# A change to a kernel

A Trainium2 kernel in raw Bass. Each change is traced through the code before it is run; then its result is given, and at the end why.

## The inputs

From the reference program:

~~~python
D_MODEL = 1024
BATCH = 1
SEQ = 1024
DEPTH = 2
GRID_W = 64
CTX_LEN = 256
EPS = 1e-6
Q_BLOCK = 128
ROPE_THETA = 10000.0
F32 = jnp.float32
POOL_WINDOWS = (2, 4, 8, 16)
POOL_GROUP = D_MODEL // 8
POOL_WIDTH = POOL_GROUP * len(POOL_WINDOWS)
DIFF_HEADS = 4
DIFF_HEAD_DIM = 64
DIFF_V_DIM = 2 * DIFF_HEAD_DIM
DIFF_QK_WIDTH = DIFF_HEADS * 2 * DIFF_HEAD_DIM
DIFF_WIDTH = DIFF_HEADS * DIFF_V_DIM
AB_IN_WIDTH = POOL_WIDTH + 2 * DIFF_QK_WIDTH + DIFF_WIDTH
AB_OUT_WIDTH = POOL_WIDTH + DIFF_WIDTH
MLA_HEADS = 16
MLA_NOPE = 64
MLA_ROPE = 32
MLA_QK = MLA_NOPE + MLA_ROPE
MLA_V = 64
MLA_Q_RANK = 384
MLA_KV_RANK = 256
FFN_HIDDEN = -(-(8 * D_MODEL) // (3 * 256)) * 256
N_AB = (DEPTH + 1) // 2
N_MLA = DEPTH // 2
kernel_name = "hybrid_pool_diffattn_mla_prefix_dit"
~~~

The reference program's inputs, by name, type and shape:

~~~text
x: float32 [1, 1024, 1024]
c: float32 [1, 1024]
ctx: float32 [1, 256, 1024]
c_ctx: float32 [1024]
mod_w: float32 [2, 1024, 6144]
mod_b: float32 [2, 6144]
norm_mix_g: float32 [2, 1024]
norm_ffn_g: float32 [2, 1024]
ffn_w_gate: float32 [2, 1024, 2816]
ffn_w_up: float32 [2, 1024, 2816]
ffn_w_down: float32 [2, 2816, 1024]
ab_w_in: float32 [1, 1024, 2048]
ab_w_out: float32 [1, 1024, 1024]
pool_w: float32 [1, 4, 128, 128]
pool_scale: float32 [1, 512]
diff_q_norm_g: float32 [1, 64]
diff_k_norm_g: float32 [1, 64]
diff_lam_q1: float32 [1, 64]
diff_lam_k1: float32 [1, 64]
diff_lam_q2: float32 [1, 64]
diff_lam_k2: float32 [1, 64]
diff_subln_g: float32 [1, 128]
mla_w_dq: float32 [1, 1024, 384]
mla_q_lat_g: float32 [1, 384]
mla_w_uq: float32 [1, 384, 1536]
mla_w_dkv: float32 [1, 1024, 288]
mla_kv_lat_g: float32 [1, 256]
mla_w_ukv: float32 [1, 256, 2048]
mla_q_norm_g: float32 [1, 96]
mla_k_norm_g: float32 [1, 96]
mla_w_out: float32 [1, 1024, 1024]
~~~

## The kernel

This version passes the check below. Parts that the changes do not touch are left out, as marked.

~~~python
from contextlib import ExitStack
import numpy as np
import concourse.bass as bass
from concourse import mybir
F32 = mybir.dt.float32
F32R = mybir.dt.float32r
ALU = mybir.AluOpType
ACT = mybir.ActivationFunctionType
AX = mybir.AxisListType
D = 1024
KT = D // 128
LAT, CTX = 1024, 256
T = LAT + CTX
# ... lines 14 to 18 left out
HEADS1, NOPE, ROPE, VD1 = 16, 64, 32, 64
QK1 = NOPE + ROPE
Q_RANK, KV_RANK = 384, 256
# ... lines 22 to 26 left out
BANK = 512
CHUNKS = ((0, 512), (512, 512), (1024, 256))
RANGES = ((0, LAT, 0), (LAT, T, 1))
TT = T // 128
QT = LAT // 128
VEC = {}
def _vec_columns():
    at = 0
# ... lines 35 to 57 left out
class Env:
# ... lines 59 to 61 left out
    def sbuf(self, ctx):
        return lambda name, shape, dt: ctx.enter_context(self.nc.sbuf_tensor(name, shape, dt))
# ... lines 64 to 67 left out
        def sem(name):
            self.live.append(self.nc.alloc_semaphore(name=name))
            return self.live[-1]
# ... lines 71 to 100 left out
    at = 0
# ... lines 102 to 109 left out
def attention0(e, qs, ks, vs, P, p1, pt, o_sb, sq, tmp, ahi, alo, pooled, mixp, w_out):
    nc, S = e.nc, e.scratch
    N, PT, RING_P = 10 * HEADS0, 6, 6
# ... lines 113 to 115 left out
        sb, sem = e.phase(ctx)
# ... lines 117 to 123 left out
        M0, CB, M1, TB, OB = 0, 2 * BANK, 2 * BANK + 2 * CTX, 5 * BANK, 7 * BANK
# ... lines 125 to 168 left out
                def values(h):
                    if h >= 2:
                        sp.wait_ge(s["pv"], 21 * (h - 1))
                    sp.dma_start(vs[:, h % 2, :, :].rearrange("p t v -> p (t v)"), S["v0"][h, :, :]).then_inc(s[f"v{h % 2}"], 16)
# ... lines 173 to 229 left out
                def turn(u):
                    J, k = pair_of(u)
                    if k == 0:
                        pe.wait_ge(s["comb"], 2 * J + 2)
                    bank_free(("u", u))
                    for x, key in enumerate(PAIRS0[J % 5][k]):
                        for y in range(2):
                            at = tbank(("u", u)) + x * 256 + y * 128
                            last = nc.tensor.transpose(e.ps[:, at:at + 128], P[:, (2 * J + y) % RING_P, key * 128:(key + 1) * 128],
                                                       e.ident[:])
                    last.then_inc(s["turn"], 1)
# ... lines 241 to 380 left out
                    nc.vector.tensor_tensor(sq[:, h % 2, 256 * p:256 * p + 256], o, o, ALU.mult).then_inc(s["sq"], 1)
# ... lines 382 to 454 left out
    for at, a, n in POOL_SEGS:
        sp.dma_start(u[:, g, at:at + n], e.scratch["u0"][g, :, a:a + n]).then_inc(e.pool_in[g], 16)
def pool_mixer(e, ahi, alo, residual, x_dram, pooled, parts, weights):
# ... lines 458 to 461 left out
    with ExitStack() as ctx:
        sb, sem = e.phase(ctx)
# ... lines 464 to 468 left out
        with nc.Block() as block:
# ... lines 470 to 481 left out
            def _(dve):
# ... lines 483 to 491 left out
                for g, w in enumerate(WINDOWS):
# ... lines 493 to 499 left out
                    while m < w:
                        dst = parts[2 * (g % 2) + m.bit_length() % 2]
# ... lines 502 to 551 left out
def heads1(e, cqh, cql, ckh, ckl, krt, ssb, spare):
    nc, S = e.nc, e.scratch
    KQ, KK = Q_RANK // 128, KV_RANK // 128
    NQ = HEADS1 * QK1
    OUTS = 8
# ... lines 557 to 560 left out
        at, taken = taken, taken + n
        ap = spare[:, at:at + n]
        return ap if len(shape) == 1 else ap.rearrange("p (a b) -> p a b", b=shape[1])
    sq, ra, rb = view(NQ), view(HEADS1, ROPE), view(HEADS1, ROPE)
# ... lines 565 to 568 left out
    at = (TT + 1) * ROPE
    krot = e.squares[:, at:at + TT * ROPE].rearrange("p (t f) -> p t f", f=ROPE)
    with ExitStack() as ctx:
        sb, sem = e.phase(ctx)
        kn, wqh = sb("h1_kn", [128, 4, NQ], F32), sb("h1_wqh", [128, 3, KQ, BANK], F32R)
        wkh, wkl = sb("h1_wkh", [128, 4, KK, BANK], F32R), sb("h1_wkl", [128, 4, KK, BANK], F32R)
# ... lines 575 to 577 left out
        at = e.ahead_at + 16 * NQ
# ... lines 579 to 589 left out
        stored = [sem(f"h1_stored{x}") for x in range(OUTS)]
        vstored = [sem(f"h1_vstored{x}") for x in range(2)]
        QB, KB, VBANK, TB = 0, 3 * BANK, (5 * BANK, 2 * BANK), 6 * BANK
        WORDER = (("q", 0), ("k", 0), ("q", 1), ("k", 1), ("q", 2), ("k", 2), ("k", 3))
        def raw(x):
            kind, n = WORDER[x]
            rows = KQ if kind == "q" else KK
            return qn[:, x % 4, 0:rows * BANK].rearrange("p (k f) -> p k f", f=BANK)
        def weight(x, low):
            kind, n = WORDER[x]
            return ((wqh, wql), (wkh, wkl))[kind == "k"][low][:, n, :, :]
        def split_at(kind, n):
            return WORDER.index((kind, n)) + 1
        TURNS = 8 * 9
# ... lines 604 to 616 stand in the diff
            @block.sync
            def _(sp):
# ... lines 619 to 628 left out
                def store_turn(t, u):
# ... lines 630 to 656 stand in the diff
                nc.gpsimd.tensor_scalar(gr[:, 0, :], gr[:, 0, :], QK1 ** -0.5, 1.0, ALU.mult, ALU.mult).then_inc(s["tab"], 1)
                pool.wait_ge(s["tab"], 1)
                for x, (dst, n) in enumerate(((tq, QT), (tk, TT))):
                    nc.gpsimd.tensor_tensor(dst, tk[:, 0:n, :], gr[:, x:x + 1, :].broadcast_to([128, n, 2 * ROPE]),
# ... lines 661 to 695 left out
            def _(pe):
                def project(out, t, ch, cl, wh, wl, n, kt):
                    a = slice(t * 128, (t + 1) * 128)
                    return products(nc, out, [(ch[:, k, a], cl[:, k, a], wh[:, n, k, :], wl[:, n, k, :]) for k in range(kt)])
                def query(t, n):
                    if t == 0:
                        pe.wait_ge(s["wlo"], split_at("q", n))
                    elif n == 0:
                        pe.wait_ge(s["qs"], 2 * t)
                    if t and n == 2:
                        pe.wait_ge(s["vlo"], 2 * t)
                    project(e.ps[:, QB + n * BANK:QB + (n + 1) * BANK], t, cqh, cql, wqh, wql, n, KQ).then_inc(s["unitq"], 1)
# ... lines 708 to 716 stand in the diff
                    if n == 0 and t:
                        pe.wait_ge(s["vlo"], 2 * t - 1)
                    if n == 1:
                        pe.wait_ge(s["qs"], 2 * min(t + 1, QT))
                        if t >= QT:
                            pe.wait_ge(s["vlo"], 2 * t)
                    project(e.ps[:, VBANK[n]:VBANK[n] + BANK], t, ckh, ckl, wkh, wkl, 2 + n, KK).then_inc(s["unitv"], 1)
                def turn(t, u):
# ... lines 725 to 727 left out
                    which, g = turn_source(n)
# ... lines 729 to 734 left out
                    if n >= WIDE:
                        pe.wait_ge(s["qs"], 2 * QT)
                    bank = turn_bank(n)
                    for x in range(2):
                        for y in range(2):
                            at = bank + x * 256 + y * 128
                            hd = 2 * (n % 8) + x
# ... lines 742 to 763 stand in the diff
                    act.wait_ge(e.pre_w[x] if x < 2 else wfull[x], 16)
                    nc.scalar.activation(weight(x, 0), raw(x), ACT.Copy).then_inc(s["whi"], 1)
                def out(t, u):
                    n = turn_number(t, u)
                    if n is None or n % 2:
                        return
                    which, g = turn_source(n)
                    act.wait_ge(s["turn"], n + 1)
                    if n >= OUTS:
# ... lines 773 to 778 stand in the diff
                        act.wait_ge(s["ssk"], t)
                    nc.scalar.activation(sq[:, 0:NQ], e.ps[:, QB:QB + NQ], ACT.Square).then_inc(s["sqq"], 1)
                def square_k(t):
                    act.wait_ge(s["unitk"], 2 * t + 2)
                    if t < QT:
# ... lines 784 to 790 stand in the diff
                        act.wait_ge(s["rq"], t)
                    nc.scalar.activation(sdq, ssq, ACT.Sqrt, bias=epsq[:, t:t + 1], scale=1.0 / QK1).then_inc(s["sdq"], 1)
                def root_k(t):
                    act.wait_ge(s["ssk"], t + 1)
                    if t:
                        act.wait_ge(s["rk"], t)
                    nc.scalar.activation(sdk, ssk, ACT.Sqrt, bias=epsk[:, t:t + 1], scale=1.0 / QK1).then_inc(s["sdk"], 1)
                def value_high(t, n):
                    act.wait_ge(s["unitv"], 2 * t + n + 1)
                    if t:
                        act.wait_ge(vstored[n], 32 * t)
                    nc.scalar.activation(vh[:, n, :], e.ps[:, VBANK[n]:VBANK[n] + BANK], ACT.Copy, scale=rc[:, t:t + 1]).then_inc(s["vhi"], 1)
                for x in range(7):
                    split(x)
# ... lines 805 to 812 stand in the diff
                    if t < QT:
                        square_q(t)
                    out(t, 3)
# ... lines 816 to 829 stand in the diff
                    dve.wait_ge(s["whi"], x + 1)
                    nc.vector.tensor_tensor(weight(x, 1), raw(x), weight(x, 0).bitcast(F32), ALU.subtract).then_inc(s["wlo"], 1)
                def out(t, u):
                    n = turn_number(t, u)
                    if n is None or n % 2 == 0:
                        return
                    which, g = turn_source(n)
                    dve.wait_ge(s["turn"], n + 1)
                    if n >= OUTS:
                        dve.wait_ge(stored[n % OUTS], 16 * (n // OUTS))
                    nc.vector.tensor_scalar(turned(n), e.ps[0:QK1, turn_bank(n):turn_bank(n) + BANK],
                                            (qg, kg)[which == "k"][:, 0:1], None, ALU.mult).then_inc(s["out1"], 1)
# ... lines 842 to 849 left out
                def sum_k(t):
                    dve.wait_ge(s["sqk"], t + 1)
                    if t:
                        dve.wait_ge(s["sdk"], t)
                    nc.vector.tensor_reduce(ssk, sq[:, 0:2 * BANK].rearrange("p (h d) -> p h d", d=NOPE), AX.X, ALU.add)\
                      .then_inc(s["ssk"], 1)
                def scale_q(t, half):
# ... lines 857 to 865 left out
                    nc.vector.tensor_tensor(qn[:, t % 4, cols].rearrange("p (h d) -> p h d", d=QK1),
                                            e.ps[:, QB + cols.start:QB + cols.stop].rearrange("p (h d) -> p h d", d=QK1),
                                            rq[:, 8 * half:8 * half + 8].rearrange("p (h o) -> p h o", o=1)
                                            .broadcast_to([128, HEADS1 // 2, QK1]), ALU.mult).then_inc(s["qs"], 1)
                def scale_k(t):
                    dve.wait_ge(s["sdk"], t + 1)
                    if t >= 2:
                        dve.wait_ge(s["kr"], t - 1)
                        dve.wait_ge(s["ks"], t - 1)
                    nc.vector.reciprocal(rk[:, t % 2, :], sdk).then_inc(s["rk"], 1)
                    dve.wait_ge(s["rk"], t + 1)
                    nc.vector.tensor_scalar(rkr[:, t % 2, :], rk[:, t % 2, :], sw[:, t:t + 1], None, ALU.mult).then_inc(s["rkr"], 1)
# ... lines 878 to 884 stand in the diff
                    dve.wait_ge(s["vhi"], 2 * t + n + 1)
                    nc.vector.scalar_tensor_tensor(vl[:, n, :], e.ps[:, VBANK[n]:VBANK[n] + BANK], rc[:, t:t + 1], vh[:, n, :].bitcast(F32),
                                                   ALU.mult, ALU.subtract).then_inc(s["vlo"], 1)
# ... lines 888 to 890 left out
                nc.vector.tensor_scalar(wc, ssb[:, 0:TT], 1.0 / KV_RANK, EPS, ALU.mult, ALU.add).then_inc(s["pre"], 1)
                nc.vector.tensor_scalar(epsq, ssb[:, 16:16 + QT], 1.0 / Q_RANK, EPS, ALU.mult, ALU.add).then_inc(s["pre"], 1)
# ... lines 893 to 897 left out
                nc.vector.tensor_reduce(ssr, krb_sq(krt, sq), AX.X, ALU.add).then_inc(s["pre"], 1)
# ... lines 899 to 903 left out
                for x in range(7):
# ... lines 905 to 913 stand in the diff
                    if t < QT:
                        sum_q(t, 0)
                    out(t, 3)
                    if t < QT:
                        sum_q(t, 1)
                        scale_q(t, 0)
# ... lines 920 to 940 stand in the diff
        raw, rec, whole = sb("a1_raw", [128, LAT], F32), sb("a1_recip", [64, LAT], F32), sb("a1_whole", [128, LAT], F32)
# ... lines 942 to 957 stand in the diff
            def head(h, par, tiles, more=True):
                for kk in range(KS):
                    step(h, par, tiles, kk, more)
# ... lines 961 to 965 left out
        with nc.Block() as block:
            @block.sync
# ... lines 968 to 979 stand in the diff
                        sp.dma_start(vs[:, par, :, at:at + VD1].bitcast(F32),
                                     S["v1"][x, :, :, bass.ds(h * VD1, VD1)].rearrange("t p v -> p t v"))\
                          .then_inc(s[f"v{par}"], 16)
                def reciprocals(g):
# ... lines 984 to 986 left out
                    sp.dma_start(S["sum"].rearrange("o (p x) -> (o p) x", p=128), cols[:, :]).then_inc(s["row"], 16)
# ... lines 988 to 1001 stand in the diff
                for N in range(RING):
# ... lines 1003 to 1006 left out
            def _(pe):
                def aux(g, par, u, first=False):
                    bank = XB + (u % 2) * BANK
# ... lines 1010 to 1020 stand in the diff
                            pe.wait_ge(s["unit"], 1)
                    if not first:
                        pe.wait_ge(s["auxr"], g * AUX + u + 1)
                    elif u >= 4:
                        pe.wait_ge(s["auxr"], u - 1)
# ... lines 1026 to 1051 left out
                def value(h, par, kk, x):
# ... lines 1053 to 1065 left out
                def step(h, par, tiles, kk, more):
                    units = list(UNITS.get(kk, ())) if more else []
                    for x in range(2):
                        if kk < KS - 1:
                            scores(h, par, kk + 1, x)
                        elif more:
                            scores(h + 1, 1 - par, 0, x)
                        for u in units[x:x + 1]:
                            aux(h + 1, 1 - par, u)
                    value(h, par, kk, 0)
                    for u in units[2:]:
                        aux(h + 1, 1 - par, u)
                    value(h, par, kk, 1)
                for u in range(AUX):
                    aux(0, 0, u, True)
                pe.wait_ge(s["rows"], 8)
                for x in range(2):
                    scores(0, 0, 0, x)
                walk(pe, step)
            def place(buf, par, tile):
                return buf[64 * par:64 * par + 64, bass.ds(tile, 1), 0:LAT].rearrange("p o t -> p (o t)")
            @block.vector
            def _(dve):
                def read_aux(g, par, u, first=False):
# ... lines 1090 to 1097 left out
                    if u < 16:
                        nc.vector.tensor_reduce(top[:, q:q + 1, c], e.ps[:, bank:bank + BANK], AX.X, ALU.max).then_inc(s["auxr"], 1)
                    else:
                        nc.vector.tensor_reduce(top[:, q:q + 2, c], e.ps[:, bank:bank + BANK].rearrange("p (q k) -> p q k", k=CTX),
                                                AX.X, ALU.max).then_inc(s["auxr"], 1)
                    if u == MAXES - 1:
# ... lines 1104 to 1131 stand in the diff
                    nc.vector.reciprocal(cols[:, :], sums[:, :]).then_inc(s["cols"], 1)
                def recip_last(g, x):
                    if x == 0:
                        dve.wait_ge(s["raw"], g + 2)
                        dve.wait_ge(s["whole"], g + 1)
# ... lines 1137 to 1145 left out
                nc.vector.tensor_copy(ident[:], e.ident[:]).then_inc(s["unit"], 1)
# ... lines 1147 to 1156 left out
            def _(act):
                def step(h, par, tiles, kk, more):
                    k = h * KS + kk
                    for x in range(2):
                        act.wait_ge(s["st"], k * 2 + x + 1)
                        if x == 0:
                            act.wait_ge(s["pv"], k + 1)
                        c = slice(x * BANK, (x + 1) * BANK)
# ... lines 1165 to 1190 stand in the diff
                    nc.scalar.activation(raw[:, :], e.ps[:, OB:OB + LAT], ACT.Copy).then_inc(s["raw"], 1)
# ... lines 1192 to 1202 stand in the diff
            @block.gpsimd
            def _(pool):
                def step(h, par, tiles, kk, more):
                    k = h * KS + kk
                    for x in range(2):
                        pool.wait_ge(s["exp"], k * 4 + 2 * x + 2 + 8)
# ... lines 1209 to 1214 stand in the diff
                for par in range(2):
                    for dst, one in ((ks[QK1:QK1 + 1, par, 0, :], 1.0), (ks[QK1:QK1 + 1, par, 1, :], 0.0), (qs[QK1:QK1 + 1, par, 1, :], 0.0)):
                        nc.gpsimd.tensor_scalar(dst, zeros[:, 0:dst.shape[1]], one, 1.0, ALU.add, ALU.mult).then_inc(s["rows"], 1)
                    pool.wait_ge(s["rows"], 4 * par + 3)
# ... lines 1219 to 1227 stand in the diff
                    split_block(e, pool, mixp, 0, N, 1024)
def krb_sq(krt, sq):
    return sq[:, 0:TT * ROPE].rearrange("p (t f) -> p t f", f=ROPE)
def partial(nc, out, pairs, k0, k1):
# ... lines 1232 to 1237 left out
def mixer_ffn(e, name, stream, h, hi, lo, n_tok, w_out, w_ffn, layer, hidden, latents=None, out=None, mixp=None, split=0):
# ... lines 1239 to 1242 left out
    which = 2 * layer + 1
# ... lines 1244 to 1247 left out
    first = Piece(stream, slots(16, 4), 1)
# ... lines 1249 to 1254 left out
    UNITS = n * KT
    ST = 7 * BANK
    KV, KR, Q0 = 2, 2, 3
    with ExitStack() as ctx:
        sb, sem = e.phase(ctx)
# ... lines 1260 to 1264 left out
        if latents:
            sq, tmp = sb(f"{name}_sq", [128, 2, BANK], F32), sb(f"{name}_tmp", [128, 3, BANK], F32)
# ... lines 1267 to 1269 left out
            raw_row, whole = [vraw[:, 0, :]], vraw[:, 0, 0:BANK]
        else:
            at = -(-nc.sbuf_base // 32) * 32
            whole = sb(f"{name}_whole", [128, KT // 2, 6, BANK], F32)
# ... lines 1274 to 1276 left out
            sq, junk = whole[:, 2, 4:6, :], whole[:, 3, 4:6, :].rearrange(flat)
# ... lines 1278 to 1293 left out
        if latents:
            e.ahead = nc.alloc_sbuf_tensor_at("h1_qn", [128, 4, NQ1], F32, offset=e.ahead_at)
            t = {x: sem(f"{name}_t_{x}") for x in ("sq", "acc", "sum", "rms", "rstd", "bc", "tmp", "nhi", "nwhole", "lo0", "lo1",
                                                   "chunk", "lsq", "hi", "lo", "kr", "add", "lsum", "turn", "krt", "ss", "spill")}
            cqh, cql, ckh, ckl, krt, ssb = latents
# ... lines 1299 to 1304 left out
            TB = 6 * BANK
        else:
            stored = sem(f"{name}_stored")
# ... lines 1308 to 1366 left out
                def load(p, i, j, at):
                    load_block(e, sp, p, i, j, w_ffn[bass.ds(at, 1), :, :].rearrange("o p f -> p (o f)"))
# ... lines 1369 to 1462 left out
                    nc.gpsimd.tensor_tensor(wl[:, slot(pos), :], of, wh[:, slot(pos), :].bitcast(F32), ALU.subtract).then_inc(s["half"], 1)
# ... lines 1464 to 1705 left out
                def turn(c):
                    a, w = CHUNKS[c]
                    pe.wait_ge(t["kr"], c + 1)
                    if c:
                        pe.wait_ge(t["krt"], c)
                    for y in range(w // 128):
                        last = nc.tensor.transpose(e.ps[:, TB + y * 128:TB + (y + 1) * 128],
                                                   part[:, a + y * 128:a + (y + 1) * 128], e.ident[:])
                    last.then_inc(t["turn"], 1)
# ... lines 1715 to 1924 left out
                def recip(d, x):
                    y = part_tiles(x)
                    dve.wait_ge(d["rms"], x + 1)
                    nc.vector.reciprocal(rstd[:, y[0]:y[-1] + 1], rms[:, y[0]:y[-1] + 1]).then_inc(d["rstd"], 1)
# ... lines 1929 to 2162 left out
                def turned(c):
                    a, w = CHUNKS[c]
                    dve.wait_ge(t["turn"], c + 1)
                    src = e.ps[:, TB:TB + w].rearrange("p (t f) -> p t f", f=128)
                    nc.vector.tensor_copy(krt[:, a // 128:(a + w) // 128, :], src[:, :, 0:ROPE]).then_inc(t["krt"], 1)
# ... lines 2168 to 2204 left out
        e.nc.vector.scalar_tensor_tensor(junk, rows, 1.0, cond[c], ALU.mult, ALU.mult, accum_out=out[:, c:c + 1]).then_inc(done, 1)
def front(e, hi, lo, x, qs, ks):
    nc, S = e.nc, e.scratch
    V, K, Q, U = V0, K0, Q0_, U0
    PEMODS, FIRST, MODS, LATER, RAW = 8, 8, 16, 24, 2
    H = HEADS0
    with ExitStack() as ctx:
        sb, sem = e.phase(ctx)
# ... lines 2213 to 2220 left out
        whole = tmp[:, 3, :]
        at = -(-nc.sbuf_base // 32) * 32
        sq = sb("f_sq", [128, 2, 768], F32)
# ... lines 2224 to 2226 left out
        FOUTS = 5
# ... lines 2228 to 2245 left out
        stored = [sem(f"f_stored{y}") for y in range(FOUTS)]
# ... lines 2247 to 2249 left out
        UNITS = 3 * KT
# ... lines 2251 to 2288 left out
                def store_v(t):
                    slot = ordinal["v", t] % FOUTS
                    sp.wait_ge(s["vcopy"], t + 1)
                    dst = S["v0"].rearrange("h p (t v) -> t p h v", v=VD0)
                    for y in range(2):
                        sp.dma_start(dst[t, :, 2 * y:2 * y + 2, :], oh[:, slot, y * 256:y * 256 + 256].rearrange("p (h v) -> p h v", h=2)
                                     .bitcast(F32)).then_inc(stored[slot], 16)
                def store_turn(n):
                    j, u, slot = n % 10 // 2, n % 2, ordinal["t", n] % FOUTS
                    dst = S["k0" if n < 10 else "q0"]
                    sp.wait_ge(s["lo"], n + 1)
                    for y, buf in enumerate((oh, ol)):
                        sp.dma_start(dst[2 * u:2 * u + 2, y, :, 256 * j:256 * j + 256].rearrange("h p t -> p h t"),
                                     buf[:, slot, :].rearrange("p (h t) -> p h t", h=2).bitcast(F32))\
                          .then_inc(stored[slot], 16)
# ... lines 2304 to 2560 left out
                def value_high(t):
                    o = ordinal["v", t]
                    act.wait_ge(s["proj"], place[V, t] + 1)
                    if o >= FOUTS:
                        act.wait_ge(stored[o % FOUTS], 32 * (o // FOUTS))
                    nc.scalar.activation(oh[:, o % FOUTS, :].bitcast(F32), e.ps[:, bank(V, t):bank(V, t) + BANK], ACT.Copy).then_inc(s["vcopy"], 1)
# ... lines 2567 to 2674 left out
                def recip(c):
                    y = part_tiles(c)
                    dve.wait_ge(s["rms"], c + 1)
                    nc.vector.reciprocal(rstd[:, y[0]:y[-1] + 1], rms[:, y[0]:y[-1] + 1]).then_inc(s["rstd"], 1)
# ... lines 2679 to 2804 left out
def _walk0():
# ... lines 2806 to 2810 left out
    turns, outs, rows = {}, [], {}
# ... lines 2812 to 2837 left out
def program(nc, dram, out):
# ... lines 2839 to 2841 left out
    with top:
        sb = e.sbuf(top)
        def sem(name):
            return top.enter_context(nc.semaphore(name))
        e.scratch = {n: nc.dram_tensor("scratch_" + n, shape, dt, kind="Internal").ap() for n, shape, dt in (
# ... lines 2847 to 2850 left out
        e.ps = top.enter_context(nc.psum_tensor("ps", [128, 8 * BANK], F32))
# ... lines 2852 to 2854 left out
        e.mod = sb("mod", [128, DEPTH * 48, 2], F32)
# ... lines 2856 to 2861 stand in the diff
        e.raw_full = [sem(f"raw_full{i}") for i in range(4)]
        e.split_hi, e.split_done, e.w_used = sem("split_hi"), sem("split_done"), sem("w_used")
        def rings(ctx, slots=4, width=1024, split=True):
            new = e.sbuf(ctx)
            e.ahead_at = -(-nc.sbuf_base // 32) * 32 + 4 * AHEAD
# ... lines 2867 to 2883 left out
        ks = [at_left(f"a0_k{x}", 139264 - 30720 * x, [128, 2, 2, T], F32R) for x in range(2)]
        qs = [at_left(f"a0_q{x}", 159744 - 30720 * x, [128, 2, T], F32R) for x in range(2)]
        with ExitStack() as c:
# ... lines 2887 to 2889 left out
            lo = nc.alloc_sbuf_tensor_at("mix0_lo", [128, KT, T], F32R, offset=at)
            front(e, hi, lo, x, qs[0], ks[0])
        late = ExitStack()
        h = late.enter_context(nc.sbuf_tensor("residual0", [128, KT, T], F32, side="right"))
        at, size = nc.sbuf_top, 4 * LAT * Q_RANK // 128
# ... lines 2895 to 2900 stand in the diff
                hi, lo = acts(c2, "mixed0")
                P, p1 = at_left("a0_p", 0, [128, 6, T], F32), at_left("a0_p1", 30720, [128, T], F32)
                sq, vs = at_left("a0_sq", 194560, [128, 2, T], F32), at_left("a0_v", 61440, [128, 2, TT, VD0], F32)
                pt = at_left("a0_pt", 169984, [128, 6, BANK], F32)
                o_sb, tmp = at_left("a0_o", 182272, [128, 2, T], F32), at_left("a0_tmp", 192512, [128, 2, 256], F32)
                gated_at, ring_at = 102400, 102400 + 8 * T
# ... lines 2907 to 2925 left out
                ckh, ckl = hid[:, 0:2, :], hid[:, 2:4, :]
# ... lines 2927 to 2934 left out
        with ExitStack() as c:
            hi, lo = acts(c, "o1", LAT)
            ring_at = -(-nc.sbuf_base // 32) * 32
# ... lines 2938 to 3011 left out
    for name, key in (("mod_b", "mod_b"), ("mix_g", "norm_mix_g"), ("ffn_g", "norm_ffn_g"), ("pool_scale", "pool_scale"),
                      ("subln_g", "diff_subln_g"), ("qlat_g", "mla_q_lat_g"), ("kvlat_g", "mla_kv_lat_g")):
        put(name, _feature_major(A[key]))
    for name, key in (("q_g0", "diff_q_norm_g"), ("k_g0", "diff_k_norm_g")):
        put(name, np.tile(A[key][0], 2)[:, None])
    for name, key in (("q_g1", "mla_q_norm_g"), ("k_g1", "mla_k_norm_g")):
# ... lines 3018 to 3042 left out
~~~

## The check

Each version is built for the chip and then run in the instruction-level simulator with its race detector on. The run must end, and the outputs must be finite and agree with the reference within bounds. A version can fail by a data race, a semaphore race, a deadlock, NaN or inf, wrong values, a read of memory that it has not written, or a refusal by the build. The simulator fills memory that was never written with NaN and refuses most reads of bytes that still belong to an earlier tile.

## Change 1, to the kernel above

~~~diff
--- before.py
+++ after.py
@@ -604,13 +604,24 @@
         def turn_number(t, u):
             n = 8 * t + u - 20
             return n if 0 <= n < TURNS else None
+        def by_act(n):
+            return n >= TURNS - 16 and n % 2 == 0
         def turn_source(n):
             return ("k" if n >= 64 or n // 8 % 2 else "q"), n // 16
-        WIDE = 8 * QT - 20
+        WIDE, LAST = 8 * QT - 20, TURNS - 8
         def turned(n):
             return (even, odd)[n % 2][:, n // 2 % (OUTS // 2), :]
         def turn_bank(n):
-            return TB + n % 2 * BANK if n < WIDE else (TB, TB + BANK, QB, QB + BANK)[(n - WIDE) % 4]
+            if WIDE <= n < WIDE + 8 or n >= LAST:
+                return (TB, TB + BANK, QB, QB + BANK)[(n - WIDE) % 4]
+            return TB + n % 2 * BANK
+        def store(n):
+            which, g = turn_source(n)
+            u8 = n % 8
+            to = S[which + "1"][2 * u8:2 * u8 + 2, :, 256 * g:256 * g + 256].rearrange("h d t -> d h t")
+            return to, turned(n).rearrange("p (h t) -> p h t", h=2)
+        def key_bank(t):
+            return QB if t == TT - 1 else KB
         def turn_before(n):
             return max((m for m in range(n) if turn_bank(m) == turn_bank(n)), default=None)
         with nc.Block() as block:
@@ -630,27 +641,33 @@
                     n = turn_number(t, u)
                     if n is None:
                         return
-                    which, g = turn_source(n)
-                    dst = S[which + "1"]
+                    if by_act(n):
+                        return
                     sp.wait_ge(s[f"out{n % 2}"], n // 2 + 1)
-                    u8 = n % 8
-                    to = dst[2 * u8:2 * u8 + 2, :, 256 * g:256 * g + 256].rearrange("h d t -> d h t")
-                    sp.dma_start(to, turned(n).rearrange("p (h t) -> p h t", h=2)).then_inc(stored[n % OUTS], 16)
+                    sp.dma_start(*store(n)).then_inc(stored[n % OUTS], 16)
                 def store_v(t, half):
                     n = 2 * t + half
                     sp.wait_ge(s["vlo"], n + 1)
                     for x, buf in enumerate((vh, vl)):
                         sp.dma_start(S["v1"][x, t, :, half * BANK:(half + 1) * BANK], buf[:, n % 2, :].bitcast(F32))\
                           .then_inc(vstored[n % 2], 16)
-                for t in range(TT + 2):
+                def first_head():
+                    sp.wait_ge(stored[0], 16 * (TURNS // OUTS))
+                    sp.wait_ge(s["unitq"], 3 * QT)
+                    load_stage(e, sp, 0)
+                for t in range(TT - 1):
                     for u in range(8):
                         store_turn(t, u)
-                        if t < TT and u in (4, 6):
+                        if u in (4, 6):
                             store_v(t, u // 6)
-                for x in range(OUTS):
-                    sp.wait_ge(stored[x], 16 * (TURNS // OUTS))
-                for x in range(2):
-                    sp.wait_ge(vstored[x], 32 * TT)
+                for half in range(2):
+                    store_v(TT - 1, half)
+                for t in range(TT - 1, TT + 2):
+                    for u in range(8):
+                        store_turn(t, u)
+                        if turn_number(t, u) == LAST + 5:
+                            first_head()
+                e.stored, e.vstored = [(x, 16 * (TURNS // OUTS)) for x in stored], [(x, 32 * TT) for x in vstored]
             @block.gpsimd
             def _(pool):
                 pool.wait_ge(s["cons"], 32)
@@ -708,9 +725,13 @@
                 def key(t, n):
                     if t == 0:
                         pe.wait_ge(s["wlo"], split_at("k", n))
+                    elif n == 0 and t < TT - 1:
+                        pe.wait_ge(s["ks"], t)
                     elif n == 0:
-                        pe.wait_ge(s["ks"], t)
-                    project(e.ps[:, KB + n * BANK:KB + (n + 1) * BANK], t, ckh, ckl, wkh, wkl, n, KK).then_inc(s["unitk"], 1)
+                        pe.wait_ge(s["out0"], WIDE // 2 + 4)
+                        pe.wait_ge(s["out1"], WIDE // 2 + 4)
+                    at = key_bank(t) + n * BANK
+                    project(e.ps[:, at:at + BANK], t, ckh, ckl, wkh, wkl, n, KK).then_inc(s["unitk"], 1)
                 def value(t, n):
                     if t == 0:
                         pe.wait_ge(s["wlo"], split_at("k", 2 + n))
@@ -742,22 +763,26 @@
                             last = nc.tensor.transpose(e.ps[0:QK1, at:at + 128],
                                                        src[:, (2 * g + y) % 4, hd * QK1:(hd + 1) * QK1], e.ident[:])
                     last.then_inc(s["turn"], 1)
-                for t in range(TT + 2):
+                for t in range(TT - 1):
                     for n in range(3):
                         if t < QT:
                             query(t, n)
                         turn(t, n)
                     for n in range(2):
-                        if t < TT:
-                            key(t, n)
+                        key(t, n)
                         turn(t, 3 + n)
-                    if t < TT:
-                        value(t, 0)
+                    value(t, 0)
                     turn(t, 5)
                     turn(t, 6)
-                    if t < TT:
-                        value(t, 1)
+                    value(t, 1)
                     turn(t, 7)
+                for n in range(2):
+                    key(TT - 1, n)
+                for n in range(2):
+                    value(TT - 1, n)
+                for t in range(TT - 1, TT + 2):
+                    for u in range(8):
+                        turn(t, u)
             @block.scalar
             def _(act):
                 def split(x):
@@ -773,6 +798,9 @@
                         act.wait_ge(stored[n % OUTS], 16 * (n // OUTS))
                     nc.scalar.activation(turned(n), e.ps[0:QK1, turn_bank(n):turn_bank(n) + BANK],
                                          ACT.Copy, scale=(qg, kg)[which == "k"][:, 0:1]).then_inc(s["out0"], 1)
+                    if by_act(n):
+                        act.wait_ge(s["out0"], n // 2 + 1)
+                        act.dma_start(*store(n)).then_inc(stored[n % OUTS], 16)
                 def square_q(t):
                     act.wait_ge(s["unitq"], 3 * t + 3)
                     if t:
@@ -784,7 +812,8 @@
                         act.wait_ge(s["ssq"], 2 * t + 2)
                     else:
                         act.wait_ge(s["ssk"], t)
-                    nc.scalar.activation(sq[:, 0:2 * BANK], e.ps[:, KB:KB + 2 * BANK], ACT.Square).then_inc(s["sqk"], 1)
+                    at = key_bank(t)
+                    nc.scalar.activation(sq[:, 0:2 * BANK], e.ps[:, at:at + 2 * BANK], ACT.Square).then_inc(s["sqk"], 1)
                 def root_q(t):
                     act.wait_ge(s["ssq"], 2 * t + 2)
                     if t:
@@ -805,8 +834,8 @@
                 act.wait_ge(s["pre"], 5)
                 nc.scalar.activation(sw, wc, ACT.Sqrt).then_inc(s["sw"], 1)
                 act.wait_ge(s["rc"], 1)
-                for t in range(TT + 2):
-                    if 1 <= t <= TT:
+                for t in range(TT - 1):
+                    if t:
                         root_k(t - 1)
                     for u in range(3):
                         out(t, u)
@@ -816,14 +845,24 @@
                     if t < QT:
                         root_q(t)
                     out(t, 4)
-                    if t < TT:
-                        square_k(t)
-                        value_high(t, 0)
+                    square_k(t)
+                    value_high(t, 0)
                     out(t, 5)
                     out(t, 6)
-                    if t < TT:
-                        value_high(t, 1)
+                    value_high(t, 1)
                     out(t, 7)
+                root_k(TT - 2)
+                square_k(TT - 1)
+                for n in range(2):
+                    value_high(TT - 1, n)
+                for u in range(2):
+                    out(TT - 1, u)
+                root_k(TT - 1)
+                for u in range(2, 8):
+                    out(TT - 1, u)
+                for t in (TT, TT + 1):
+                    for u in range(8):
+                        out(t, u)
             @block.vector
             def _(dve):
                 def split(x):
@@ -878,7 +917,7 @@
                     if t >= 4:
                         dve.wait_ge(s["turn"], 16 * (t // 2) - 16)
                     nc.vector.tensor_tensor(kn[:, t % 4, :].rearrange("p (h d) -> p h d", d=QK1)[:, :, 0:NOPE],
-                                            e.ps[:, KB:KB + 2 * BANK].rearrange("p (h d) -> p h d", d=NOPE),
+                                            e.ps[:, key_bank(t):key_bank(t) + 2 * BANK].rearrange("p (h d) -> p h d", d=NOPE),
                                             rk[:, t % 2, :].rearrange("p (h o) -> p h o", o=1).broadcast_to([128, HEADS1, NOPE]),
                                             ALU.mult).then_inc(s["ks"], 1)
                 def value_low(t, n):
@@ -905,9 +944,9 @@
                     split(x)
                 dve.wait_ge(s["sw"], 1)
                 nc.vector.reciprocal(rc, sw).then_inc(s["rc"], 1)
-                for t in range(TT + 2):
+                for t in range(TT - 1):
                     out(t, 0)
-                    if 1 <= t <= TT:
+                    if t:
                         scale_k(t - 1)
                     out(t, 1)
                     out(t, 2)
@@ -920,21 +959,33 @@
                     out(t, 4)
                     if t < QT:
                         scale_q(t, 1)
-                    if t < TT:
-                        value_low(t, 0)
+                    value_low(t, 0)
                     out(t, 5)
-                    if t < TT:
-                        sum_k(t)
+                    sum_k(t)
                     out(t, 6)
-                    if t < TT:
-                        value_low(t, 1)
+                    value_low(t, 1)
                     out(t, 7)
+                scale_k(TT - 2)
+                sum_k(TT - 1)
+                for n in range(2):
+                    value_low(TT - 1, n)
+                for u in range(4):
+                    out(TT - 1, u)
+                scale_k(TT - 1)
+                for u in range(4, 8):
+                    out(TT - 1, u)
+                for t in (TT, TT + 1):
+                    for u in range(8):
+                        out(t, u)
+def load_stage(e, sp, h):
+    for name, at, n, done in (("k1", 0, T, e.stage_k), ("q1", T, LAT, e.stage_q)):
+        sp.dma_start(e.stage[0:QK1, at:at + n], e.scratch[name][bass.ds(h, 1), :, :].rearrange("o p t -> p (o t)")).then_inc(done, 16)
 def attention1(e, oh, ol, residual, mixp, w_out, ring_at):
     nc, S = e.nc, e.scratch
     with ExitStack() as ctx:
         sb, sem = e.phase(ctx)
-        qs = nc.alloc_sbuf_tensor_at("a1_q", [128, 2, 2, LAT], F32R, offset=ring_at)
-        ks = nc.alloc_sbuf_tensor_at("a1_k", [128, 2, 2, T], F32R, offset=ring_at + 16 * LAT)
+        ks = nc.alloc_sbuf_tensor_at("a1_k", [128, 2, 2, T], F32R, offset=ring_at)
+        qs = nc.alloc_sbuf_tensor_at("a1_q", [128, 2, 2, LAT], F32R, offset=ring_at + 16 * T)
         vs = sb("a1_v", [128, 2, TT, 3 * VD1], F32R)
         p = sb("a1_p", [128, 2, LAT], F32)
         ph, pl = sb("a1_ph", [128, 2, LAT], F32R), sb("a1_pl", [128, 2, LAT], F32R)
@@ -942,16 +993,18 @@
         top, neg = sb("a1_top", [128, QT, 3], F32), sb("a1_negmax", [128, QT], F32R)
         ident = sb("a1_ident", [128, 128], F32R)
         sums, cols = sb("a1_sums", [128, LAT // 128], F32), sb("a1_cols", [128, LAT // 128], F32)
-        s = {x: sem("a1_" + x) for x in ("unit", "zero", "k0", "k1", "q0", "q1", "qkhi", "qklo", "v0", "v1", "rows", "aux", "auxr", "neg", "st", "exp", "pl",
+        assert nc.sbuf_base <= e.stage_at
+        s = {x: sem("a1_" + x) for x in ("unit", "zero", "qkhi", "qklo", "v0", "v1", "rows", "aux", "auxr", "neg", "st", "exp", "pl",
                                          "pv", "raw", "sums", "cols", "row", "rec", "last", "whole", "ohi", "out", "x")}
         OB, XB = 4 * BANK, 6 * BANK
         KS, MAXES = TT, 20
         AUX = MAXES + 2
-        UNITS = {2: range(0, 4), 3: range(4, 7), 4: range(7, 10), 5: range(10, 13), 6: range(13, 16), 7: range(16, 20), 8: range(20, 22)}
-        def whole_keys(par, a, b):
-            return ks[0:QK1, par, 1, a:b].bitcast(F32)
-        def whole_queries(par, a, b):
-            return qs[0:QK1, par, 1, a:b].bitcast(F32)
+        UNITS = {0: range(0, 3), 1: range(3, 5), 2: range(5, 8), 3: range(8, 11), 4: range(11, 14), 5: range(14, 16), 6: range(16, 18),
+                 7: range(18, 20), 8: range(20, 22)}
+        def whole_keys(a, b):
+            return e.stage[0:QK1, a:b]
+        def whole_queries(a, b):
+            return e.stage[0:QK1, T + a:T + b]
         def unit(u):
             return (u // 2, u % 2) if u < 16 else (2 * (u - 16), 2)
         def walk(eng, step):
@@ -968,12 +1021,10 @@
             def _(sp):
                 free_at_start(sp, [(s["auxr"], 2), (s["exp"], 8), (s["pv"], 2), (s["raw"], 1),
                                    (s["whole"], 1), (s["ohi"], 1), (s["out"], 1), (s["neg"], 1)])
-                def load(h, par, first):
-                    if not first:
-                        sp.wait_ge(s["st"], h * 2 * KS - 2 * KS)
-                    sp.dma_start(whole_keys(par, 0, T), S["k1"][bass.ds(h, 1), :, :].rearrange("o p t -> p (o t)")).then_inc(s[f"k{par}"], 16)
-                    sp.dma_start(whole_queries(par, 0, LAT), S["q1"][bass.ds(h, 1), :, :].rearrange("o p t -> p (o t)"))\
-                      .then_inc(s[f"q{par}"], 16)
+                def keys_and_queries(h):
+                    sp.wait_ge(s["qklo"], h * 2)
+                    load_stage(e, sp, h)
+                def values(h, par, first=False):
                     if not first:
                         sp.wait_ge(s["pv"], h * KS - KS + 2)
                     for x, at in ((0, 0), (1, 2 * VD1)):
@@ -988,14 +1039,19 @@
                     sp.wait_ge(s["row"], g * 16 + 16)
                     sp.wait_ge(s["whole"], g + 1)
                     sp.dma_start(rec[:, :], S["sum"].broadcast_to([64, LAT])).then_inc(s["rec"], 16)
-                load(0, 0, True)
-                load(1, 1, True)
+                for x, n in (*e.vstored, *e.stored):
+                    sp.wait_ge(x, n)
+                values(0, 0, True)
+                values(1, 1, True)
+                keys_and_queries(1)
                 for k in range(KT):
                     sp.dma_start(residual[:, k, :], S["h"][k, :, :]).then_inc(s["x"], 16)
                 with each(sp, HEADS1 // 2 - 1) as i:
-                    load(i * 2 + 2, 0, False)
+                    keys_and_queries(i * 2 + 2)
+                    values(i * 2 + 2, 0)
                     reciprocals(i * 2)
-                    load(i * 2 + 3, 1, False)
+                    keys_and_queries(i * 2 + 3)
+                    values(i * 2 + 3, 1)
                     reciprocals(i * 2 + 1)
                 reciprocals(HEADS1 - 2)
                 sp.wait_ge(s["st"], 2 * KS * HEADS1)
@@ -1010,11 +1066,11 @@
                     if first:
                         bank = (XB, XB + BANK, OB, OB + BANK)[u % 4]
                     if u == 0:
-                        pe.wait_ge(s["qkhi"], g * 5 + 3)
+                        pe.wait_ge(s["qkhi"], g * 4 + 2)
                     if u == 8:
-                        pe.wait_ge(s["qkhi"], g * 5 + 4)
+                        pe.wait_ge(s["qkhi"], g * 4 + 3)
                     if u == 16:
-                        pe.wait_ge(s["qkhi"], g * 5 + 5)
+                        pe.wait_ge(s["qkhi"], g * 4 + 4)
                     if u == MAXES:
                         pe.wait_ge(s["neg"], g + 2)
                         if first:
@@ -1104,28 +1160,39 @@
                         dve.wait_ge(s["auxr"], g * AUX + MAXES + 2)
                         nc.vector.tensor_reduce(neg[:, :], top[:, :, :], AX.X, ALU.max, negate=True).then_inc(s["neg"], 1)
                 def step(h, par, tiles, kk, more):
-                    if tiles[1] is not None and kk == 1:
-                        recip(h - 1)
+                    if more and kk == 0:
+                        high_parts(h, h + 1, 1 - par)
                     if more:
                         for u in UNITS.get(kk, ()):
                             if u == 0:
                                 dve.wait_ge(s["neg"], h + 2)
                             read_aux(h + 1, 1 - par, u)
-                    if more and kk == 3:
+                    if more and kk == 0:
                         keys_low(h + 1, 1 - par)
-                    if more and kk == 5:
+                    if tiles[1] is not None and kk == 1:
+                        recip(h - 1)
+                    if more and kk == 1:
                         queries_low(h + 1, 1 - par)
-                    if tiles[1] is not None and kk == 6:
+                    if tiles[1] is not None and kk == 5:
                         dve.wait_ge(s["rec"], h * 16)
                         divide(h - 1, 1 - par)
-                    if tiles[1] is not None and kk == 9:
+                    if tiles[1] is not None and kk == 8:
                         low(h - 1, 1 - par, tiles[1])
+                def high_parts(h, g, par):
+                    if not isinstance(h, int) or h:
+                        dve.wait_ge(s["st"], h * 2 * KS)
+                    dve.wait_ge(e.stage_k, g * 16 + 16)
+                    nc.vector.tensor_copy(ks[0:QK1, par, 0, 0:LAT], whole_keys(0, LAT)).then_inc(s["qkhi"], 1)
+                    dve.wait_ge(e.stage_q, g * 16 + 16)
+                    for a in (0, BANK):
+                        nc.vector.tensor_copy(qs[0:QK1, par, 0, a:a + BANK], whole_queries(a, a + BANK)).then_inc(s["qkhi"], 1)
+                    nc.vector.tensor_copy(ks[0:QK1, par, 0, LAT:T], whole_keys(LAT, T)).then_inc(s["qkhi"], 1)
                 def keys_low(g, par):
-                    dve.wait_ge(s["qkhi"], g * 5 + 5)
-                    nc.vector.tensor_tensor(ks[0:QK1, par, 1, :], whole_keys(par, 0, T), ks[0:QK1, par, 0, :].bitcast(F32),
+                    dve.wait_ge(s["qkhi"], g * 4 + 4)
+                    nc.vector.tensor_tensor(ks[0:QK1, par, 1, :], whole_keys(0, T), ks[0:QK1, par, 0, :].bitcast(F32),
                                             ALU.subtract).then_inc(s["qklo"], 1)
                 def queries_low(g, par):
-                    nc.vector.tensor_tensor(qs[0:QK1, par, 1, :], whole_queries(par, 0, LAT), qs[0:QK1, par, 0, :].bitcast(F32),
+                    nc.vector.tensor_tensor(qs[0:QK1, par, 1, :], whole_queries(0, LAT), qs[0:QK1, par, 0, :].bitcast(F32),
                                             ALU.subtract).then_inc(s["qklo"], 1)
                 def recip(g):
                     dve.wait_ge(s["sums"], g * 16 + 16)
@@ -1165,26 +1232,10 @@
                         b = e.ps[:, (kk % 2) * 2 * BANK + x * BANK:(kk % 2) * 2 * BANK + (x + 1) * BANK]
                         nc.scalar.activation(ph[:, kk % 2, c], b, ACT.Exp).then_inc(s["exp"], 1)
                         nc.scalar.activation(p[:, kk % 2, c], b, ACT.Exp).then_inc(s["exp"], 1)
-                        if more and kk == 1:
-                            keys_high(h + 1, 1 - par, x * BANK, x * BANK + BANK)
-                            if x == 1:
-                                queries_high(h + 1, 1 - par, 0)
-                        if more and kk == 2 and x == 0:
-                            queries_high(h + 1, 1 - par, BANK)
-                    if more and kk == 3:
-                        keys_high(h + 1, 1 - par, LAT, T)
                     if kk == 0 and tiles[1] is not None:
                         copy_out(h - 1)
-                    if kk == 9 and tiles[1] is not None:
+                    if kk == 8 and tiles[1] is not None:
                         high(h - 1, 1 - par, tiles[1])
-                def keys_high(g, par, a, b):
-                    if a == 0:
-                        act.wait_ge(s[f"k{par}"], (g - par) * 8 + 16)
-                    nc.scalar.activation(ks[0:QK1, par, 0, a:b], whole_keys(par, a, b), ACT.Copy).then_inc(s["qkhi"], 1)
-                def queries_high(g, par, a):
-                    if a == 0:
-                        act.wait_ge(s[f"q{par}"], (g - par) * 8 + 16)
-                    nc.scalar.activation(qs[0:QK1, par, 0, a:a + BANK], whole_queries(par, a, a + BANK), ACT.Copy).then_inc(s["qkhi"], 1)
                 def copy_out(g):
                     act.wait_ge(s["pv"], g * KS + KS + 2)
                     act.wait_ge(s["whole"], g + 1)
@@ -1192,11 +1243,14 @@
                 def high(g, par, tile):
                     act.wait_ge(s["whole"], g + 2)
                     nc.scalar.activation(place(oh, par, tile), whole[64 * par:64 * par + 64, :], ACT.Copy).then_inc(s["ohi"], 1)
-                for x in range(2):
-                    keys_high(0, 0, x * BANK, x * BANK + BANK)
-                for x in range(2):
-                    queries_high(0, 0, x * BANK)
-                keys_high(0, 0, LAT, T)
+                for x, n in e.vstored:
+                    act.wait_ge(x, n)
+                act.wait_ge(e.stage_k, 16)
+                nc.scalar.activation(ks[0:QK1, 0, 0, 0:LAT], whole_keys(0, LAT), ACT.Copy).then_inc(s["qkhi"], 1)
+                act.wait_ge(e.stage_q, 16)
+                for a in (0, BANK):
+                    nc.scalar.activation(qs[0:QK1, 0, 0, a:a + BANK], whole_queries(a, a + BANK), ACT.Copy).then_inc(s["qkhi"], 1)
+                nc.scalar.activation(ks[0:QK1, 0, 0, LAT:T], whole_keys(LAT, T), ACT.Copy).then_inc(s["qkhi"], 1)
                 walk(act, step)
                 copy_out(HEADS1 - 1)
                 high(HEADS1 - 1, 1, HEADS1 // 2 - 1)
@@ -1209,6 +1263,8 @@
                         c = slice(x * BANK, (x + 1) * BANK)
                         nc.gpsimd.tensor_tensor(pl[:, kk % 2, c], p[:, kk % 2, c], ph[:, kk % 2, c].bitcast(F32),
                                                 ALU.subtract).then_inc(s["pl"], 1)
+                for x, n in e.stored:
+                    pool.wait_ge(x, n)
                 zeros = p[:].rearrange("p x t -> p (x t)")[QK1:QK1 + 1, :]
                 nc.gpsimd.memset(zeros, 0.0).then_inc(s["zero"], 1)
                 pool.wait_ge(s["zero"], 1)
@@ -1219,9 +1275,9 @@
                     nc.gpsimd.tensor_scalar(vs[:, par, :, VD1:2 * VD1], e.sel[:, 2:2 + VD1].rearrange("p (o v) -> p o v", o=1)
                                             .broadcast_to([128, TT, VD1]), 1.0, 1.0, ALU.mult, ALU.mult).then_inc(s["rows"], 1)
                     pool.wait_ge(s["rows"], 4 * par + 4)
-                pool.wait_ge(s["qkhi"], 5)
-                for whole, hi, lo in ((whole_keys(0, 0, T), ks[0:QK1, 0, 0, :], ks[0:QK1, 0, 1, :]),
-                                      (whole_queries(0, 0, LAT), qs[0:QK1, 0, 0, :], qs[0:QK1, 0, 1, :])):
+                pool.wait_ge(s["qkhi"], 4)
+                for whole, hi, lo in ((whole_keys(0, T), ks[0:QK1, 0, 0, :], ks[0:QK1, 0, 1, :]),
+                                      (whole_queries(0, LAT), qs[0:QK1, 0, 0, :], qs[0:QK1, 0, 1, :])):
                     nc.gpsimd.tensor_tensor(lo, whole, hi.bitcast(F32), ALU.subtract).then_inc(s["qklo"], 1)
                 walk(pool, step)
                 for N in range(RING):
@@ -2856,6 +2912,7 @@
         e.squares = sb("squares", [128, T], F32)
         e.gain = sb("gain", [128, 4, KT, 2], F32)
         e.consts, e.pre_k, e.pre_q = sem("consts"), sem("pre_k"), sem("pre_q")
+        e.stage_k, e.stage_q = sem("stage_k"), sem("stage_q")
         e.pre_w = [sem(f"pre_w{x}") for x in range(2)]
         e.pool_in = [sem(f"pool_in{g}") for g in range(len(WINDOWS))]
         e.pool_w, e.pool_edge, e.pool_zero = sem("pool_w"), sem("pool_edge"), sem("pool_zero")
@@ -2895,6 +2952,8 @@
         cqh, cql = (nc.alloc_sbuf_tensor_at(f"cq_{x}", [128, Q_RANK // 128, LAT], F32R, offset=at + y * size)
                     for y, x in enumerate(("hi", "lo")))
         spare = nc.alloc_sbuf_tensor_at("heads_spare", [128, 4096], F32, offset=at + 2 * size)
+        e.stage_at = at + size
+        e.stage = nc.alloc_sbuf_tensor_at("stage", [128, T + LAT], F32, offset=e.stage_at)
         with ExitStack() as c:
             hid = e.sbuf(c)("hidden0", [128, 4, T], F32R)
             with ExitStack() as c2:
~~~

### Trace

1. Hunks in order.
- heads1 helpers: `by_act`, `LAST` = 64, a new `turn_bank`, `store`, and `key_bank` (tile 9 goes to QB).
- heads1 sync: even stores from n = 56 leave SP, `first_head` is added, and the final store waits become lists in `e`.
- heads1 PE: key(9) waits on out0/out1, and the tail is reordered.
- heads1 ACT: stores for `by_act`, `key_bank` in `square_k`, tail reordered.
- heads1 DVE: `key_bank` in the ks scaling, tail reordered. `load_stage` is new.
- attention1 buffers: ks at ring_at, qs at ring_at + 16*T; raw keys and queries move to `e.stage`; semaphores k0..q1 go; an assert on `nc.sbuf_base`; UNITS start at 0.
- attention1 sync: one stage, gated by qklo; values load separately; residual loads stay at the start.
- PE: qkhi is 4 per head. DVE: `high_parts` is added. ACT: its high copies go except for head 0. Pool: waits on `e.stored`, qkhi 4.
- program: `stage_k`, `stage_q`, and `stage` [128, 2304] F32 at `at + size`.

2. Is tile 9's key bank free? WIDE = 44. Turns 44..51 use banks 6,7,0,1 and repeat; n = 51 is t=8, u=7. key(9,0) waits out0 >= 26 and out1 >= 26. Even turns 0..50 make 26, odd turns 1..51 make 26. Banks 0 and 1 are therefore drained. value(9,0) waits vlo 17 and value(9,1) waits vlo 18, the last readers of banks 5 and 2. These close.

3. Do the late turns overwrite tile 9's keys? Turns 52..63 use banks 6 and 7; 66, 67, 70, 71 use banks 0 and 1. Turn 64 is ("k", 4), which needs tiles 8 and 9. Its source wait is in omitted lines 729 to 734, so that one wait cannot be read. Parity of `turn_before` is kept: bank 6 passes 48 to 52, and bank 0 passes 50 to 66.

4. Can the tail hang? ACT: root_k(8) needs ssk 9, square_k(9) needs unitk 20 and ssk 9. DVE: scale_k(8) needs sdk 9, sum_k(9) needs sqk 10 and sdk 9. value_high(9) needs vstored 288, supplied by SP's loop through t=8. value_low needs vhi 19 and 20. ACT then does out 52, then root_k(9) with ssk 10 and rk 9. DVE's out 53 and 55 do not wait for sdk 10. No cycle among the printed waits.

5. Two queues increment stored[0]: is that a semaphore race? out(56) waits stored[0] >= 112, so SP's seventh store has landed before ACT issues the eighth. Out(64) waits 128. ACT waits out0 >= n//2+1 before its DMA. Ordered.

6. Does `first_head` read complete data? Heads 0 and 1 come from n%8 = 0: 0,8,...,64, nine stores on stored[0]. The wait is 16*(72//8) = 144. Head 0 is complete. The stage lies on cql: size = 4*1024*384//128 = 12288 bytes and the stage needs 2304*4 = 9216. unitq >= 24 ends all reads of cql. Closed, and spare begins at at + 24576.

7. attention1 counts. Head 0 has four ACT increments of qkhi; each later head has four from `high_parts`. PE waits g*4+2, +3, +4, matching keys 0..1023, first queries, and so on: order is keys, query 0, query 1, last keys. u=0 sees 2, u=8 sees 3, u=16 sees 4. `keys_and_queries(1)` waits qklo 2, both Pool subtractions. For h=2 it waits 4, both DVE subtractions of head 1. stage_k is waited g*16+16 with one load outstanding. Good.

8. Is `high_parts` early enough and late enough? For g = h+1 it waits st >= h*20, all score steps of head h-1, the last readers of that parity. PE issued those before its step for head h. DVE reads aux units in the same UNITS order. No cycle found.

9. Who else owns the stage's bytes during attention1? Residual0 is [128, 8, 1280] F32, 40960 bytes, on the right. at is `nc.sbuf_top` after it; cqh, cql and spare (12288+12288+16384 = 40960) cover it exactly. With the usable 208 KiB per partition that the Trainium skill's SBUF page gives, the top is 212992, at <= 172032 and the stage is 184320..193536 at the highest.

10. What must fit beside it? o1 hi and lo 65536; ks and qs 20480+16384 = 36864; vs 2*10*192*4 = 15360; p, ph, pl 24576; raw, rec, whole 12288 (recip's left-out companions aside). Sum 154624, before ident and the persistent tensors. The residual of attention1 receives `S["h"][k, :, :]` for 8 tiles, at least 8*1024*4 = 32768 bytes. 154624+32768 = 187392 exceeds 184320. Above the stage only 19456 bytes remain, too few for the residual.

11. So residual and stage cannot be disjoint under that top. If the residual is on the left, `assert nc.sbuf_base <= e.stage_at` fails. If it is on the right, as residual0 is, it spans 180224..212992 and contains the stage; the assert looks only at the left stack. Its allocation is in lines left out, so the side is not known. A top without the 16 KiB reserve, 229376, would put the stage at 200704 and leave room for a left residual; the printed text does not show that.

12. The right-side case, followed through. SP issues:
`keys_and_queries(1)`
`sp.dma_start(residual[:, k, :], S["h"][k, :, :]).then_inc(s["x"], 16)`
No wait stands between them. Slice k=1 starts at 180224+4096 = 184320, the first byte of the stage. The Trainium skill's DMA page says two DMAs on one queue are not ordered without a completion semaphore. Both write partitions 0..95 of the same bytes, and DVE's `whole_keys` copy waits only stage_k >= 32. Nothing orders it against the residual writes either. Later head loads would also destroy the residual.

13. Remaining places. ACT's first copies wait `e.vstored` and Pool and SP wait `e.stored`; the exact addresses of vh, vl, even and odd are left out. Engine operands are legal: SBUF copies on VectorE starting at partition 0, DMA from ACT.

14. Weighing. The heads1 tail and the counters close. The space sum is the fault: the stage is placed in the retired residual0 region while attention1 refills a residual that cannot avoid it with a 208 KiB partition. The likelier layout is the right side, giving unordered DMA writes at the start of attention1; the left side would give the assert instead. Doubt remains over the unseen allocation and the true top. The forecast is a data race on the stage.

Verdict before the run: it fails with a data race (chance of passing: 42 in 100).

### Result

The version failed with a semaphore race.

~~~text
SemaphoreRace: DVE (I-13643) increments semaphore 209:a1_auxr from 4 to 5 and is not ordered after PE (I-12326)'s wait for it >= 3, which can be met by SP (I-12130) (incremented it to 2) and also by this update: on hardware the wait may pass after either.
~~~

## Trying a fix

PE's wait is `pe.wait_ge(s["auxr"], u - 1)` at u = 4 of head 0. It counts SP's 2 from `free_at_start` and DVE's read of unit 0. The update from 4 to 5 is DVE's third read. Without SP's 2, three reads alone reach 3. Previously ACT's first copies waited for k0, whose load SP issued after `free_at_start`, so ACT, PE and DVE followed it. Change 1 replaced that wait with `act.wait_ge(e.stage_k, 16)`, met by `first_head` in heads1, before `free_at_start`. The other seven starting counts lost the same order. ACT must see all eight before its first qkhi increment, from which PE and DVE follow; waiting there keeps the early load, unlike waiting for the values.

~~~diff
--- before.py
+++ after.py
@@ -1000,4 +1000,6 @@
         KS, MAXES = TT, 20
         AUX = MAXES + 2
+        FREED = [(s["auxr"], 2), (s["exp"], 8), (s["pv"], 2), (s["raw"], 1),
+                 (s["whole"], 1), (s["ohi"], 1), (s["out"], 1), (s["neg"], 1)]
         UNITS = {0: range(0, 3), 1: range(3, 5), 2: range(5, 8), 3: range(8, 11), 4: range(11, 14), 5: range(14, 16), 6: range(16, 18),
                  7: range(18, 20), 8: range(20, 22)}
@@ -1020,6 +1022,5 @@
             @block.sync
             def _(sp):
-                free_at_start(sp, [(s["auxr"], 2), (s["exp"], 8), (s["pv"], 2), (s["raw"], 1),
-                                   (s["whole"], 1), (s["ohi"], 1), (s["out"], 1), (s["neg"], 1)])
+                free_at_start(sp, FREED)
                 def keys_and_queries(h):
                     sp.wait_ge(s["qklo"], h * 2)
@@ -1244,5 +1245,5 @@
                     act.wait_ge(s["whole"], g + 2)
                     nc.scalar.activation(place(oh, par, tile), whole[64 * par:64 * par + 64, :], ACT.Copy).then_inc(s["ohi"], 1)
-                for x, n in e.vstored:
+                for x, n in (*FREED, *e.vstored):
                     act.wait_ge(x, n)
                 act.wait_ge(e.stage_k, 16)
~~~

DVE's reads now follow ACT's qkhi copies through PE, and these follow SP's starting counts, so the third read is ordered after every increment that PE's wait counted. SP raises the counts before its own waits, so no cycle is visible. No buffer or count changes. The doubt is what the early stop hid: the residual loads that step 12 feared come later and may still overlap the stage, and the left-out part of the starting code is unread. Chance of passing: 66 in 100.

The patched version passed the check.

The run confirms that ACT's wait closes the race and answers the overlap doubt; the patch was not run on a chip. It is a cure with more order than the reported race needs. "ACT must see all eight" is too strict: seeing the credit of `a1_auxr` alone would order the reported update. "The other seven" overstates: the first `divide`, whose left-out lines should raise `whole`, still waits for `rec`, loaded after the credits.

## Why change 1 failed

By the rule behind the message, an update that can also meet a wait must be ordered after that wait or after the increments that the wait counted.

By the code's arithmetic only the checker objects: SP supplies at most 2, so the wait at u = 4 needs at least one DVE read, which frees the bank (`u % 4`) that it reuses. A late credit only delays PE. Not run on a chip.

The trace in hindsight. Step 7 counted `qkhi` as 2, 3 and 4 and ended "Good" without asking which chain the removed `act.wait_ge(s[f"k{par}"], ...)` had carried. Step 13 named ACT's first waits without asking what they had replaced, step 14's claim that the counters close was false for `a1_auxr`, and no step visited the unchanged pair `free_at_start(sp, [(s["auxr"], 2), ...` and `pe.wait_ge(s["auxr"], u - 1)`. Following u = 4 back from PE through `qkhi` to `e.stage_k` would have shown a load issued in the previous phase, before the credits.

The placement fault that step 14 concluded from steps 9 to 12 was false, though their byte sums are right. The argument took 208 KiB as the allocator's top and built a stage and residual overlap on it, though step 11 itself noted that 229376 leaves room. The patched version keeps the stage, the residual loads and the assert unchanged, and neither the assert nor the race detector objected, so the claimed overlap is not there.

To carry over. When a phase's first load moves to an earlier phase, check every semaphore that starts with a credit from that queue: a real increment that can also meet a wait on a sum of credit and real increments must still be ordered after that wait or after the increments that the wait counts, for example by some signal issued after the credit that reaches the first engine that waits.
